# A change to a kernel

A Trainium2 kernel in raw Bass. Each change is traced through the code before it is run; then its result is given, and at the end why.

## The inputs

From the reference program:

~~~python
D_MODEL = 1024
BATCH = 1
SEQ = 512
DEPTH = 2
D_RNN = 1024
RNN_BLOCKS = 16
RNN_BLOCK = D_RNN // RNN_BLOCKS
CONV_WIDTH = 4
LRU_C = 8.0
N_HEADS = 16
QK_NOPE = 64
QK_ROPE = 32
V_HEAD = 64
Q_LORA = 384
KV_LORA = 256
ROPE_THETA = 10000.0
Q_BLOCK = 128
D_MIX = N_HEADS * V_HEAD
IN_WIDTH = 2 * D_RNN + Q_LORA + KV_LORA + QK_ROPE + 2 * D_MIX
D_FF = 3 * D_MODEL
FFN_CONV_WIDTH = 3
ALPHA = (2 * DEPTH) ** 0.25
BETA = (8 * DEPTH) ** -0.25
EPS = 1e-6
NEG_INF = -1e30
HY_WIDTH = D_MODEL // 4
HY_GROUPS = 4
ATT_WIDTH = D_MODEL // 2
ATT_HEADS = 4
ATT_HEAD_DIM = ATT_WIDTH // (2 * ATT_HEADS)
POOL_WINDOWS = (2, 4, 8, 16)
POOL_WIDTH = D_MODEL - HY_WIDTH - ATT_WIDTH
POOL_GROUP = POOL_WIDTH // len(POOL_WINDOWS)
IN_WIDTH_2 = 3 * HY_WIDTH + 3 * ATT_WIDTH + POOL_WIDTH
ROPE_THETA_2 = 500000.0
ROPE_DIM = ATT_HEAD_DIM // 4
HY_EMB = 33
HY_BANDS = (HY_EMB - 1) // 2
HY_FILTER_HIDDEN = 64
HY_DECAY_TARGET = 1e-2
HY_FAST_DECAY = 0.3
HY_SLOW_DECAY = 1.5
HY_SHIFT = 0.0
def setup_inputs(seed=0):
    out = dict(first_inputs(seed))
    for name, value in second_inputs(seed + 1).items():
        if name != "x":
            out[name + "_2"] = value
    return out
def setup_inputs(seed=0):
    import zlib
    import numpy as np
    out = dict(_drawn_inputs(seed))
    spreads = {}
    factors = {'gx_b': 8.0,
     'ga_b': 27.099,
     'q_norm_g': 8.0,
     'kv_norm_g': 8.0,
     'ffn_conv_b': 3.672,
     'hy_conv_b_2': 3.948,
     'hy_fb1_2': 6.194,
     'hy_freq1_2': 5.392,
     'hy_fb2_2': 4.656,
     'hy_freq2_2': 5.101,
     'att_lq1_2': 7.924,
     'att_lk1_2': 5.522,
     'att_lk2_2': 11.13,
     'att_subln_g_2': 3.466,
     'pool_b_2': 7.706,
     'pool_scale_2': 4.454,
     'moe_bgc_2': 7.952,
     'moe_bgf_2': 25.298,
     'ple_bg_2': 26.165,
     'att_lq2_2': 4.401}
    for name, (base, spread) in spreads.items():
        noise = np.random.default_rng([zlib.crc32(name.encode()), seed]).standard_normal(out[name].shape)
        drawn = base * np.exp(spread * noise) if base else spread * noise
        out[name] = jnp.asarray(drawn.astype(out[name].dtype))
    for name, factor in factors.items():
        out[name] = (out[name] * factor).astype(out[name].dtype)
    return out
~~~

## The kernel

This version passes the check below. Parts that the changes do not touch are left out, as marked.

~~~python
from contextlib import ExitStack
import numpy as np
import concourse.bass as bass
from concourse import mybir
F32 = mybir.dt.float32
F32R = mybir.dt.float32r
I32 = mybir.dt.int32
ALU = mybir.AluOpType
ACT = mybir.ActivationFunctionType
AXX = mybir.AxisListType.X
ds = bass.ds
P = 128
S = 512
D = 1024
DEPTH = 2
HEAD = 1
C8 = D // P
# ... lines 18 to 22 left out
FC = FF // P
SCALE1 = float((NOPE + ROPE) ** -0.5)
EPS1 = 1e-6
PAIRS = HEADS // 2
# ... lines 27 to 59 left out
    at, out = 0, {}
# ... lines 61 to 70 left out
        self.sem, self.n, self.off = sem, 0, 0
# ... lines 72 to 92 left out
    def at(self, name, kb, shape, dt=F32):
        size = int(np.prod(shape[1:])) * 4
        off = self.base + int(kb * 1024)
        assert off + size <= self.end, (name, off + size - self.end)
        return self.nc.alloc_sbuf_tensor_at(name, shape, dt, offset=off)
class Shared:
    def __init__(self, nc, mem, ps):
        self.ps = ps
        self.xh = mem.at("xh", 0, [P, C8, S], F32R)
        self.xl = mem.at("xl", 16, [P, C8, S], F32R)
        self.ring = mem.at("ring", 32, [P, RAW, 8 * P])
        self.wh = mem.at("wh", 48, [P, SPLIT, 8, P], F32R)
        self.wl = mem.at("wl", 56, [P, SPLIT, 8, P], F32R)
# ... lines 106 to 114 left out
def split_unit(g, nc, sem, sh, slot, split_slot, n, apart=None):
    g.sem_inc(sem["w_turn"], 1)
    raw = sh.ring[:, slot, :]
    hi, lo = (t.rearrange("p a b -> p (a b)") for t in apart or (sh.wh[:, split_slot, :, :], sh.wl[:, split_slot, :, :]))
    nc.gpsimd.tensor_scalar(hi, raw, 1.0, 0.0, ALU.mult, ALU.add).then_inc(sem["w_hi"], 1)
    g.wait_ge(sem["w_hi"], n + 1)
    nc.gpsimd.tensor_tensor(lo, raw, hi, ALU.subtract).then_inc(sem["w_split"], 1)
def stream_units(sp, sem, ring, d_w, first, start, stop):
    u = start
    while u < stop:
        turns = (stop - u) // RAW
        if u % RAW or not turns:
            sp.wait_ge(sem["w_split"], u + 1)
# ... lines 128 to 130 left out
        with sp.Fori(0, turns) as i:
            for j in range(RAW):
                sp.wait_ge(sem["w_split"], i * RAW + (u + j + 1))
                load_unit(sp, sem, ring, d_w, j, i * RAW + (first + u + j + RAW))
        u += turns * RAW
def split_units(g, nc, sem, sh, start, stop):
    def split(n, arrived, slot, split_slot):
        if arrived is not None:
            g.wait_ge(sem[f"w_in{slot}"], arrived)
        g.wait_ge(sem["unit_done"], n + 1)
# ... lines 141 to 160 left out
def three(nc, out, wh, wl, xh, xl, first, last, **kw):
    nc.tensor.matmul(out, wh, xh, start=first, stop=False, **kw)
    nc.tensor.matmul(out, wh, xl, start=False, stop=False, **kw)
    return nc.tensor.matmul(out, wl, xh, start=False, stop=last, **kw)
def unit_products(pe, nc, sem, sh, xh, xl, bank, n, parity, first=True, last=True, ready=None, order=range(8), apart=None):
    pe.wait_ge(sem["w_split"], n + 1)
    wh, wl = apart or (sh.wh[:, parity, :, :], sh.wl[:, parity, :, :])
    for k in order:
        if ready is not None and k in ready:
            pe.wait_ge(sem[ready[k][0]], ready[k][1])
        mm = three(nc, bank, wh[:, k, :], wl[:, k, :], xh[:, k, :], xl[:, k, :],
# ... lines 172 to 186 stand in the diff
    return at
def shifted_norm(nc, sem, sh, r, z0, x0, t0, ident, ones_c, ones_d, eps, eps_copy, gain, shift, sqb, sqa, za, tk, of_x):
    ps, z, xh, xl = sh.ps, sh.z, sh.xh, sh.xl
    ps_shift, ps_res, ps_acc, ps_sum, ps_sq = ps[:, 4, :], ps[:, 5, :], ps[:, 6, :], ps[:, 7, :], ps[:, 4, :]
# ... lines 191 to 193 left out
    class Tensor:
        def first_mean(self, pe):
            pe.wait_ge(sem["z_ready"], z0 + 1)
            nc.tensor.matmul(ps_shift, ones_c, z[:, 0, :], start=True, stop=True).then_inc(sem["shift_mm"], 1)
        def sums(self, pe, filling=lambda step: None):
# ... lines 199 to 209 left out
            pe.wait_ge(sem["z_ready"], z0 + C8)
# ... lines 211 to 221 left out
    class Vector:
        def before(self, dve, do, m):
# ... lines 224 to 229 left out
            V.scalar_tensor_tensor(z[:, m, :], xl[:, m, :], ALPHA, ps_res, ALU.mult, ALU.add).then_inc(sem["t_taken"], 1)
# ... lines 231 to 233 left out
        def add(self, dve, do, m, bank):
            V = nc.vector
            if of_x and m < 2:
                V.scalar_tensor_tensor(z[:, m, :], z[:, m, :], ALPHA, bank, ALU.mult, ALU.add).then_inc(sem["z_ready"], 1)
            else:
                V.tensor_tensor(z[:, m, :], z[:, m, :], bank, ALU.add).then_inc(sem["z_ready"], 1)
            dve.wait_ge(sem["z_ready"], z0 + m + 1)
# ... lines 241 to 246 left out
            elif m == 2:
                do(V.tensor_tensor(ps_acc, za, z[:, m, :], ALU.add))
            elif m == C8 - 2:
                V.tensor_tensor(za, z[:, m, :], ps_acc, ALU.add).then_inc(sem["za_ready"], 1)
            elif 2 < m < C8 - 2:
# ... lines 252 to 277 left out
    class Scalar:
        def residual(self, act, m):
            if m:
                act.wait_ge(sem["t_taken"], t0 + m)
            nc.scalar.activation(ps_res, xh[:, m, :], ACT.Copy, scale=ALPHA).then_inc(sem["t_ready"], 1)
        def root_there(self, act):
            nc.scalar.activation(eps_copy, eps, ACT.Sqrt).then_inc(sem["sqrt_there"], 1)
        def squares(self, act, m):
            if m < 2:
                act.wait_ge(sem["zs_ready"], 2 * r + m + 1)
            else:
                act.wait_ge(sem["z_ready"], z0 + m + 1)
                act.wait_ge(sem["sq_acc"], r * (C8 - 2) + (m - 2 if m > 2 else 1))
            nc.scalar.activation(sqb[:, m % 2, :], z[:, m, :], ACT.Square).then_inc(sem["sq_part"], 1)
        def root(self, act):
            act.wait_ge(sem["var_ready"], r + 1)
            nc.scalar.activation(std, var, ACT.Sqrt, bias=eps).then_inc(sem["std_there"], 1)
# ... lines 295 to 301 stand in the diff
            if m:
                g.wait_ge(sem["sq_part"], r * C8 + m + 1)
            if m == 1:
                nc.gpsimd.tensor_tensor(sqa, sqb[:, 0, :], sqb[:, 1, :], ALU.add).then_inc(sem["sq_acc"], 1)
# ... lines 306 to 308 left out
        def low_parts(self, g):
            for k in range(C8):
                g.wait_ge(sem["xa_ready"], x0 + k + 1)
                nc.gpsimd.tensor_tensor(xl[:, k, :], z[:, k, :], xh[:, k, :], ALU.subtract).then_inc(sem["x_ready"], 1)
    return Tensor(), Vector(), Scalar(), Pool()
def entry_sums(nc, sem, sh, r, x0, ident, ones_d, bias, shift_b, eps, sqb, sqa, tk):
    ps, z = sh.ps, sh.z
    ps_bias, ps_sums, ps_sq, ps_sq7, ps_delta = ps[:, 7, 256:256 + C8], ps[:, 1, 0:4 * C8], ps[:, 3, 0:4], ps[:, 2, 0:4], ps[:, 4, :]
    delta, square, var, std, rstd, part = (tk[:, n, :] for n in range(6))
    class Tensor:
        def mean_bias(self, pe):
            nc.tensor.matmul(ps_bias, ones_d, bias, start=True, stop=True).then_inc(sem["bias_mm"], 1)
        def sums(self, pe):
# ... lines 322 to 325 left out
            for k in range(C8):
                pe.wait_ge(sem["xa_ready"], x0 + k + 1)
# ... lines 328 to 336 left out
    class Vector:
        def shift(self, dve, do):
            V = nc.vector
            dve.wait_ge(sem["bias_mm"], 1)
            do(V.reduce_sum(part[:, 0:1], ps_bias, AXX))
            do(V.tensor_scalar(shift_b, bias, part[:, 0:1], None, ALU.subtract))
# ... lines 343 to 354 left out
    class Scalar:
        def rows(self, act, gain, zn):
            def square(k):
                act.wait_ge(sem["xa_ready"], x0 + k + 1)
# ... lines 359 to 361 left out
            for k in range(C8 + 1):
                if k < C8:
                    act.wait_ge(sem["zn_ready"], zn + k + 1)
                    nc.scalar.activation(z[:, k, :], z[:, k, :], ACT.Identity, scale=gain(k), bias=shift_b[:, k:k + 1]
                                         ).then_inc(sem["xa_ready"], 1)
# ... lines 367 to 369 left out
            nc.scalar.activation(std, var, ACT.Sqrt, bias=eps).then_inc(sem["std_there"], 1)
# ... lines 371 to 380 left out
def entry_norm(nc, sem, sh, ident, par, g0, b0, tk):
    ps, z, xh, xl = sh.ps, sh.z, sh.xh, sh.xl
# ... lines 383 to 388 left out
        V = nc.vector
# ... lines 390 to 393 left out
            V.tensor_tensor(z[:, k, :], z[:, k, :], ps_rstd, ALU.mult).then_inc(sem["in_rows"], 1)
            if k + 2 < C8:
                do(V.tensor_tensor(z[:, k + 2, :], z[:, k + 2, :], ps_delta, ALU.subtract))
    def scalar(act):
# ... lines 398 to 411 stand in the diff
def reduce_angle(dve, nc, step, r, ang, n):
    step.step(dve, nc.vector.tensor_scalar(n, ang, 1.0 / TWO_PI, MAGIC, ALU.mult, ALU.add))
    step.step(dve, nc.vector.tensor_scalar(n, n, -MAGIC, None, ALU.add))
    step.step(dve, nc.vector.scalar_tensor_tensor(r, n, -PI2_A, ang, ALU.mult, ALU.add))
# ... lines 416 to 418 left out
def first_block(nc, mem, sh, d_x, d_pos, d_cst, d_w, d_gw, d_par, d_par2):
    with ExitStack() as ctx:
        ps, xh, xl = sh.ps, sh.xh, sh.xl
        at = mem.at
# ... lines 423 to 458 left out
        sqa = at("sqa", 180, [P, S])
        za = at("za", 182, [P, S])
        ones_c = at("ones_c", 203.1875, [P, P])
# ... lines 462 to 468 stand in the diff
                 "kpe_ready", "dve_step", "ang_ready", "sin_ready", "abs_ready", "expl_ready", "lru_ready", "half_ready",
                 "gate_mm", "gate_sig", "a_ready", "th_ready", "w1_ready", "m2_ready", "mu_ready", "g_ready", "rnn_done",
                 "v_mm", "v_ready", "q_mm", "k_mm", "qn_ready", "qr_ready", "k_ready", "s_mm", "nmax_ready", "p_ready",
                 "t_mm", "pt_ready", "pn_ready", "y_mm", "y_taken", "merged", "gb_sig", "ga_sig",
                 "ff_tap", "ff_conv", "ff_gelu", "ff_done", "bias_mm"])
        sem, sem_range = sems(nc, ctx, names)
# ... lines 475 to 478 left out
        def col(layer, name, k=0):
            return one(pars[layer], k + PAR1[name][0])
# ... lines 481 to 502 left out
        norms = [shifted_norm(nc, sem, sh, 2 * layer + n, (2 * layer + n) * C8, (2 * layer + n) * C8, layer * C8, ident, ones_c[:, :],
                              ones_d[:, :], eps[:, 3:4], eps[:, 2:3],
                              lambda k, layer=layer, n=n: col(layer, f"ln{n + 1}_g", k), lambda k, layer=layer, n=n: col(layer, f"ln{n + 1}_b", k),
# ... lines 506 to 510 left out
        with nc.Block() as block:
            @block.sync
            def _(sp):
# ... lines 514 to 531 left out
                for layer in range(DEPTH):
                    at = counts(layer, PER1)
                    gates_from = U_X // 2
                    if layer:
                        stream_units(sp, sem, sh.ring, d_w, 0, layer * U1, layer * U1 + gates_from)
                        sp.wait_ge(sem["x_ready"], at("x_ready", 0))
# ... lines 538 to 550 left out
            def _(g):
# ... lines 552 to 560 left out
                g.wait_ge(sem["w_split"], 1)
                nc.gpsimd.tensor_tensor(lo, raw, hi, ALU.subtract).then_inc(sem["w_split"], 1)
# ... lines 563 to 583 left out
            def _(pe):
                pe.sem_inc(sem["unit_done"], SPLIT)
                for layer in range(DEPTH):
                    at = counts(layer, PER1)
                    def unit(bank, n, parity, xh=sh.xh, xl=sh.xl, **kw):
                        unit_products(pe, nc, sem, sh, xh, xl, bank, at("w_split", n), parity, **kw)
                    if layer:
                        two_units(pe, nc, sem, sh, xh, xl, (ps[:, 0, :], ps[:, 1, :]), layer * U1, 0, at("x_ready", -C8))
                    for u in range(2 if layer else 0, U_X):
                        if u >= 4:
                            pe.wait_ge(sem["lat_evac"], at("lat_evac", u - 3))
                        unit(ps[:, u % 4, :], u, u % 2, apart=apart_x if layer and u == 2 else None,
                             ready=None if layer or u else {k: ("first_xl", k + 1) for k in range(C8)})
# ... lines 597 to 610 left out
                    def values(c):
                        n = U_V + c
                        pe.wait_ge(sem["w_split"], at("w_split", n + 1))
                        for t in range(4):
# ... lines 615 to 619 left out
                            for k in range(KVC):
                                wh, wl = (w[:, n % 2, 4 * k:4 * k + 4, :].rearrange("p a b -> p (a b)") for w in (sh.wh, sh.wl))
                                mm = three(nc, ps[:, v_bank(t), :], lat_h[:, k, tok], lat_l[:, k, tok], wh, wl,
                                           k == 0, k == KVC - 1)
                            mm.then_inc(sem["unit_done" if t == 3 else "v_mm"], 1)
# ... lines 625 to 641 left out
                    def project_q(pp, half, bank):
# ... lines 643 to 646 left out
                        mm.then_inc(sem["unit_done" if half else "q_mm"], 1)
# ... lines 648 to 653 left out
                    def half_gate(bank, n, half):
                        if half == 0:
                            pe.wait_ge(sem["w_split"], at("w_split", n + 1))
# ... lines 657 to 659 left out
                        if half:
                            mm.then_inc(sem["unit_done"], 1)
# ... lines 662 to 685 left out
                    def weigh(p):
                        pe.wait_ge(sem["pt_ready"], at("pt_ready", 6 * p + 6))
                        for j in range(4):
                            for i in range(2):
                                h = 2 * p + i
                                mm = nc.tensor.matmul(ps[64 * i:64 * i + 64, 5, j * P:S], vals[:, j, h * VH:h * VH + VH],
                                                      pt[:, i, PT_KEYS[j]:PT_KEYS[j] + (4 - j) * P], start=(j == 0), stop=(j == 3),
                                                      skip_group_check=True)
                        mm.then_inc(sem["y_mm"], 1)
                    def project_early(p):
                        n = qk_unit(p + 1)
                        pe.wait_ge(sem["w_split"], at("w_split", n + 1))
# ... lines 698 to 711 left out
                    pe.wait_ge(sem["w_split"], at("w_split", U_QK0 + 1))
# ... lines 713 to 756 left out
                    for m in range(C8):
                        if m >= 4:
                            pe.wait_ge(sem["z_ready"], at("z_ready", m - 3))
                        unit(ps[:, m % 4, :], U_OUT + m, m % 2, merged_h, merged_l,
                             ready={C8 - 1: ("merged", at("merged", PAIRS))} if m == 0 else None)
# ... lines 762 to 769 left out
                    two_units(pe, nc, sem, sh, xh, xl, (ps[:, 0, :], ps[:, 1, :]), at("w_split", U_UP), U_UP % 2, at("x_ready", 0))
# ... lines 771 to 778 left out
                            pe.wait_ge(sem["z_ready"], at("z_ready", C8 + m - 3))
# ... lines 780 to 793 left out
            def _(act):
# ... lines 795 to 803 left out
                for layer in range(DEPTH):
# ... lines 805 to 808 left out
                        act.wait_ge(sem["unit_done"], at("unit_done", SPLIT + u + 1))
# ... lines 810 to 833 left out
                    for m in range(C8):
                        act.wait_ge(sem["unit_done"], at("unit_done", SPLIT + U_X + m + 1))
                        nc.scalar.activation(rnn_in[:, m, :], ps[:, x_bank(m), :], ACT.Identity, scale=col(layer, "conv_w", 3 * C8 + m),
                                             bias=col(layer, "conv_b", m)).then_inc(sem["x_tap"], 1)
                        if m == 0:
                            for n, (bank, width) in enumerate(((4, KVC * P), (5, QC * P))):
                                act.wait_ge(sem["lat_mm"], at("lat_mm", n + 1))
                                nc.scalar.activation(stat[:, n, :], ps[:, bank, :], ACT.Sqrt, scale=float(D) / width,
                                                     bias=eps[:, 3:4]).then_inc(sem["lat_std"], 1)
# ... lines 843 to 852 left out
                                act.wait_ge(sem["unit_done"], at("unit_done", SPLIT + U_V + c + 1))
# ... lines 854 to 861 left out
                        act.wait_ge(sem["unit_done"], at("unit_done", SPLIT + g_unit(m) + 1))
# ... lines 863 to 865 left out
                            act.wait_ge(sem["unit_done"], at("unit_done", SPLIT + qk_unit(h // 2) + 1))
# ... lines 867 to 905 left out
                        act.wait_ge(sem["unit_done"], at("unit_done", SPLIT + gate_unit(p, 0) + 1))
                        nc.scalar.activation(tb[:, :], ps[:, 6, :], ACT.Tanh, scale=0.5).then_inc(sem["gb_sig"], 1)
                        evac_pt(h + 1)
                        act.wait_ge(sem["unit_done"], at("unit_done", SPLIT + gate_unit(p, 1) + 1))
# ... lines 910 to 920 left out
                    with act.Fori(0, FC // 4) as i:
                        for j in range(4):
                            f = i * 4 + j
                            act.wait_ge(sem["ff_done"], at("ff_done", HEAD + (f - 1 if j else f)))
                            for half in range(2):
                                act.wait_ge(sem["unit_done"], at("unit_done", SPLIT + f * 2 + (U_UP + half + 1)))
                                nc.scalar.activation(taps[:, j % 2, half, :], ps[:, 2 * j + half, :], ACT.Identity,
                                                     scale=col(layer, "ffw", f + (2 * 2 * FC + half * FC)),
                                                     bias=col(layer, "ffb", f + half * FC)).then_inc(sem["ff_tap"], 1)
# ... lines 930 to 942 left out
            def _(dve):
# ... lines 944 to 947 left out
                nc.vector.tensor_tensor(sh.wl[:, 0, :, :].rearrange("p a b -> p (a b)"), sh.ring[:, 0, :],
                                        sh.wh[:, 0, :, :].rearrange("p a b -> p (a b)"), ALU.subtract).then_inc(sem["w_split"], 1)
                for k in range(C8):
                    dve.wait_ge(sem["first_xh"], k + 1)
                    nc.vector.tensor_tensor(xl[:, k, :], sh.z[:, k, :], xh[:, k, :], ALU.subtract).then_inc(sem["first_xl"], 1)
# ... lines 953 to 966 left out
                for layer in range(DEPTH):
# ... lines 968 to 1060 left out
                    def rotate_q(h, bank):
                        buf = h % 2
                        if buf:
                            dve.wait_ge(sem["unit_done"], at("unit_done", SPLIT + qk_unit(h // 2) + 1))
# ... lines 1065 to 1145 left out
                    def residual(norm, u0, per_tile, shift=None):
                        for m in range(C8):
                            if shift is not None and m == 4:
                                shift(dve, do)
                            norm.before(dve, do, m)
                            dve.wait_ge(sem["unit_done"], at("unit_done", SPLIT + u0 + (m + 1) * per_tile))
# ... lines 1152 to 1154 left out
                    with dve.Fori(0, FC // 4) as i:
                        step.enter(i, 4 * 5)
                        for j in range(4):
                            f = i * 4 + j
                            for half in range(2):
                                dve.wait_ge(sem["ff_tap"], at("ff_tap", f * 2 + half + 1))
                                for s in (1, 2):
                                    out = taps[:, j % 2, half, s:]
                                    ins = V.scalar_tensor_tensor(
                                        out, ps[:, 2 * j + half, 0:S - s], col(layer, "ffw", f + ((2 - s) * 2 * FC + half * FC)),
# ... lines 1165 to 1175 left out
                    residual(norms[2 * layer + 1][1], U_DOWN, DOWN_PER, entry[1].shift if layer == DEPTH - 1 else None)
# ... lines 1177 to 1207 left out
V_PLEG = V_OUT + C8
U2 = V_PLEG + C8
PLE_EARLY = 4
PAR2, NPAR2 = columns([("hw", 9 * HYC), ("hb", 3 * HYC), ("fb1", 1), ("fr1", 1), ("fb2", 1), ("fr2", 1),
                       ("bias", HYC), ("lq1", 1), ("lq2", 1), ("lk1", 1), ("lk2", 1), ("lam0", 1), ("lam1", 1),
                       ("sub_g", 1), ("pool_b", PC), ("pool_s", PC), ("in_g", C8), ("in_b", C8), ("ln1_g", C8),
# ... lines 1214 to 1216 left out
RT, NRT = columns([("tri", P), ("iota", P), ("base", EXPERTS), ("over", EXPERTS), ("tile", TILES), ("tok", 8),
                   ("spare", TILES - EXPERTS), ("first", 4)])
TAB, NTAB = columns([("z", S), ("win", 4 * HW), ("trig", 2 * S), ("icnt", PC * S)])
PADW = 8
# ... lines 1221 to 1227 stand in the diff
        "pool_y": PC, "poolm_mm": PC, "pool_done": PC, "vt_mm": HYC, "vt_hi": HYC, "vt_ready": HYC, "dft_mm": 3 * NG, "even_out": NF,
        "spec_evac": 2 * NF, "ys_ready": NG, "hy_done": HYC, "lam_prod": 1, "lam_mm": 1, "lam_exp": 1, "s_mm2": 4 * AHEADS,
        "nmax2": 4 * AHEADS, "p_ready2": 8 * AHEADS, "a_ready2": 4 * AHEADS, "t_mm2": 4 * AHEADS, "at_ready": 4 * AHEADS,
        "o_mm2": 4 * AHEADS, "o_sc": 4 * AHEADS, "o_sq": 4 * AHEADS, "o_std": AHEADS, "o_nrm": AHEADS, "ot_mm": AHEADS,
# ... lines 1232 to 1236 left out
        "zt_mm": 4, "zt_taken": 4, "tk_mean": 4, "tk_sq": 4, "tk_std": 4, "tk_norm": 4, "xt_mm": 8, "pg_sig": C8, "pp_done": C8, "pt_hi": 4, "pt_lo": 4,
# ... lines 1238 to 1241 left out
def second_block(nc, mem, sh, sems_before, d_cst, d_tab, d_w, first_unit, d_par, d_p, d_pw, d_rt, d_eu, d_ed, xrows, ypicks, out):
    with ExitStack() as ctx:
        ps, z, xh, xl = sh.ps, sh.z, sh.xh, sh.xl
# ... lines 1245 to 1254 left out
        stacks = [tuple(at_(f"st_{name}{h}", off, [P, S], F32R) for name, off in zip(("qa", "qb", "ka", "kb", "kl"), offs))
                  for h, offs in enumerate(((116, 118, 124, 126, 132), (120, 122, 138, 140, 134), (92, 100, 94, 102, 142), (96, 104, 116, 118, 132)))]
# ... lines 1257 to 1291 left out
        earlier = at_("earlier", 154.75, [P, 5 * EXPERTS])
# ... lines 1293 to 1338 left out
        sem, sem_range = sems(nc, ctx, names)
        def chunk(t, k):
            return t[:, k, :] if isinstance(k, int) else t[:, ds(k, 1), :]
        def col(name, k=0, n=1, rows=P):
            at_ = PAR2[name][0] + k
            return par[0:rows, at_:at_ + n]
# ... lines 1345 to 1363 left out
        LAST_FIRST = (6, 7, 0, 1, 2, 3, 4, 5)
        entry = entry_norm(nc, sem, sh, sh.cst[:, 0:P], par, PAR2["in_g"][0], PAR2["in_b"][0], tk1)
# ... lines 1366 to 1369 left out
        with nc.Block() as block:
            @block.sync
            def _(sp):
                for layer in range(DEPTH):
                    at = counts(layer, PER2)
                    if layer == 0:
                        sp.sem_inc(sem["par_in2"], 16)
                    a, w = TAB["z"]
                    sp.dma_start(emb[:, :], d_tab[:, a:a + w]).then_inc(sem["tab_in"], 16)
                    a, w = TAB["icnt"]
                    sp.dma_start(icnt[:, :, :], d_tab[:, a:a + w].rearrange("p (a n) -> p a n", a=PC)).then_inc(sem["tab_in"], 16)
# ... lines 1381 to 1392 left out
                    stream_units(sp, sem, sh.ring, d_w, first_unit, layer * U2, layer * U2 + V_OUT + 2)
                    sp.wait_ge(sem["s_mm2"], at("s_mm2", 4 * AHEADS))
                    load_ple(early_p[:, :, :], early_w[:, :, :].rearrange("p a b -> p (a b)"), 0)
                    stream_units(sp, sem, sh.ring, d_w, first_unit, layer * U2 + V_OUT + 2, layer * U2 + V_PLEG)
                    sp.wait_ge(sem["unit_done"], at("unit_done", SPLIT + V_PLEG))
# ... lines 1398 to 1404 left out
                    stream_units(sp, sem, sh.ring, d_w, first_unit, layer * U2 + V_PLEG, min(layer * U2 + U2, DEPTH * U2 - RAW))
# ... lines 1406 to 1411 left out
                    if layer + 1 < DEPTH:
                        sp.dma_start(par[:, :], d_par[layer + 1:layer + 2].rearrange("a p n -> p (a n)")).then_inc(sem["par_in2"], 16)
# ... lines 1414 to 1426 left out
                for i, k in enumerate(LAST_FIRST):
                    done = "x_ready" if i % 2 else "xa_ready"
                    sp.wait_ge(sem[done], DEPTH * PER2[done] + i // 2 + 1)
# ... lines 1430 to 1432 left out
            def _(g):
                step = Count(sem["pool_step"])
                g.sem_inc(sem["w_split"], SPLIT + 1)
# ... lines 1436 to 1438 left out
                for layer in range(DEPTH):
# ... lines 1440 to 1454 left out
                    def fold(q):
                        G = nc.gpsimd
                        for part in range(2):
                            up, down = yfull[q][:, part, 0, :], yfull[q][:, part, 1, :]
                            for parity in range(2):
                                G.tensor_tensor(folded[:, 2 * part + parity, :], up, down, ALU.subtract if part != parity else ALU.add
# ... lines 1461 to 1467 left out
                    u0 = layer * U2
# ... lines 1469 to 1485 left out
                    split_units(g, nc, sem, sh, u0 + V_PLEG + SPLIT, u0 + U2)
# ... lines 1487 to 1519 left out
                    for j in range(TILES):
                        if layer + 1 < DEPTH and j in NEXT_AT:
                            n = u0 + U2 + NEXT_AT.index(j)
# ... lines 1523 to 1530 left out
                        if j:
                            scatter_rows(j - 1)
                    scatter_rows(TILES - 1)
# ... lines 1534 to 1539 stand in the diff
                    g.wait_ge(sem[f"es_up{n}"], DEPTH * PER2[f"es_up{n}"])
                    g.wait_ge(sem[f"es_dn{n}"], DEPTH * PER2[f"es_dn{n}"])
                nc.gpsimd.dma_reset(sem_range)
            @block.tensor
            def _(pe):
                pe.sem_inc(sem["unit_done"], SPLIT)
                for layer in range(DEPTH):
                    at = counts(layer, PER2)
                    T = nc.tensor
                    def unit(bank, n, parity, rh=xh, rl=xl, **kw):
                        unit_products(pe, nc, sem, sh, rh, rl, bank, at("w_split", n), parity, **kw)
# ... lines 1551 to 1554 left out
                    two_units(pe, nc, sem, sh, xh, xl, (ps[:, 6, :], ps[:, 7, :]), at("w_split", V_POOL), 0, at("x_ready", 0),
                              **({"order": LAST_FIRST, "at_first": 2} if layer else {}))
                    def filters(t):
                        if t >= 2:
                            pe.wait_ge(sem["kf_win"], at("kf_win", t - 1))
                        T.matmul(ps[:, 6 + t % 2, :], hid[0:FH, 1, tokens(t)], col("fw3", 0, 2 * HW, FH),
                                 start=True, stop=True).then_inc(sem["filt_mm"], 1)
                    for n in range(2 * AC):
# ... lines 1563 to 1565 left out
                        if n == 0:
                            pe.wait_ge(sem["par_in2"], at("par_in2", 16))
                            pe.wait_ge(sem["tab_in"], at("tab_in", 32))
                            pe.wait_ge(sem["pool_in"], at("pool_in", PC))
                            T.matmul(ps[0:FH, 6, :], col("fw1", 0, FH, FEMB), emb[0:FEMB, :],
# ... lines 1571 to 1575 left out
                        if n == 3:
                            pe.wait_ge(sem["sine"], at("sine", 1))
                            pe.wait_ge(sem["lam_exp"], at("lam_exp", 1))
                            T.matmul(ps[0:FH, 7, :], col("fw2", 0, FH, FH), hid[0:FH, 0, :], start=True, stop=True
# ... lines 1580 to 1585 left out
                    for q in range(AC):
# ... lines 1587 to 1589 left out
                        pe.wait_ge(sem["w_split"], at("w_split", n + 1))
                        for kk in range(2):
                            k = 2 * q + kk
                            for t in range(4):
                                tok = slice(t * P, t * P + P)
                                mm = three(nc, ps[:, t, :], xh[:, k, tok], xl[:, k, tok], flat(sh.wh, n, kk), flat(sh.wl, n, kk),
                                           k == 0, k == 7, skip_group_check=True)
                        mm.then_inc(sem["unit_done"], 1)
# ... lines 1598 to 1613 left out
                    def spectra(n):
                        q, part, parity = n // 4, n // 2 % 2, n % 2
# ... lines 1616 to 1619 left out
                        if n % 4 == 0:
                            pe.wait_ge(sem["w_split"], at("w_split", u + 1))
# ... lines 1622 to 1624 left out
                        for half in range(2):
                            b_, t = 4 * part + 2 * parity + half, 2 * parity + half
                            mm = three(nc, ps[:, 6 + parity, :], sh.wh[:, u % 2, b_, :], sh.wl[:, u % 2, b_, :],
                                       rhs3_h[:, t, cols], rhs3_l[:, t, cols], half == 0, half == 1)
                        mm.then_inc(sem["unit_done" if n % 4 == 3 else "dft_mm"], 1)
                    def inverse(q):
# ... lines 1631 to 1634 left out
                        pe.wait_ge(sem["w_split"], at("w_split", n + 1))
                        for i in range(NF):
                            row = i // 2 * NF + 2 * q + i % 2
                            wh, wl = (w[:, n % 2, 2 * i:2 * i + 2, :].rearrange("p a b -> p (a b)") for w in (sh.wh, sh.wl))
# ... lines 1639 to 1642 left out
                        mm.then_inc(sem["unit_done"], 1)
# ... lines 1644 to 1719 left out
                    def out_pair(chunks, units=(0, 1)):
                        for m in units:
# ... lines 1722 to 1724 left out
                            if k == mix_order[-1]:
                                mm.then_inc(sem["unit_done"], 1)
                    pe.wait_ge(sem["att_done"], at("att_done", AHEADS - 1))
                    for m in range(2):
                        pe.wait_ge(sem["w_split"], at("w_split", V_OUT + m + 1))
# ... lines 1730 to 1737 left out
                    for m in range(2, C8):
                        if m >= 4:
                            pe.wait_ge(sem["z_ready"], at("z_ready", C8 + m - 3))
# ... lines 1741 to 1755 left out
                    two_units(pe, nc, sem, sh, xh, xl, (ps[:, 0, :], ps[:, 1, :]), at("w_split", V_PLEG), V_PLEG % 2, at("x_ready", C8))
                    pe.wait_ge(sem["router_ready"], at("router_ready", 1))
                    pe.wait_ge(sem["xa_ready"], at("xa_ready", 2 * C8))
# ... lines 1759 to 1871 left out
                    for c in range(4):
                        pe.wait_ge(sem["tk_norm"], at("tk_norm", c + 1))
                        for i, k in enumerate(LAST_FIRST):
                            mm = T.transpose(ps[:, k, c * P:c * P + P], yg[:, 2 * c, k * P:k * P + P], ident)
                            if i % 4 == 3:
                                mm.then_inc(sem["xt_mm"], 1)
            @block.scalar
            def _(act):
                for layer in range(DEPTH):
# ... lines 1881 to 1884 left out
                    act.wait_ge(sem["x_ready"], at("x_ready", C8))
# ... lines 1886 to 1889 left out
                    def hy_tile(j):
                        u = HY_ORDER[j]
                        act.wait_ge(sem["unit_done"], at("unit_done", SPLIT + hy_unit(j) + 1))
# ... lines 1893 to 1898 left out
                    for n in range(PC):
                        act.wait_ge(sem["unit_done"], at("unit_done", SPLIT + V_POOL + n + 1))
                        A(pool[:, n, PADW:PADW + S], ps[:, 6 + n, :], ACT.Copy).then_inc(sem["pool_in"], 1)
                    for n in range(2 * AC):
                        act.wait_ge(sem["unit_done"], at("unit_done", SPLIT + V_QK + n + 1))
                        A(qk[:, n, :], ps[:, n % 4, :], ACT.Copy, scale=0.125 if n < AC else 1.0).then_inc(sem["proj_evac2"], 1)
# ... lines 1905 to 1928 left out
                    act.wait_ge(sem["unit_done"], at("unit_done", SPLIT + V_V + AC))
# ... lines 1930 to 1940 left out
                    def expo(n):
# ... lines 1942 to 1944 left out
                        for c in range(2):
                            A(pexp[:, n % 2, c, :], ps[:, 2 * (n % 2) + c, :], ACT.Exp,
                              bias=small[:, n % 2, 2 + c:3 + c], accum_out=small[:, n % 2, 4 + c:5 + c]
# ... lines 1948 to 1953 left out
                    def head_out(n):
# ... lines 1955 to 1959 left out
                        A(osb[:, h % 2, b, :], ps[:, 5, 0:P], ACT.Copy, scale=r).then_inc(sem["o_sc"], 1)
# ... lines 1961 to 1966 left out
                        if n == 3:
                            act.wait_ge(sem["norm_raw"], at("norm_raw", 1))
                            A(lamt[:, 6:8], lamt[:, 6:8], ACT.Sqrt, bias=eps[:, 1:2]).then_inc(sem["norm_std"], 1)
# ... lines 1970 to 1992 left out
                    for m in range(C8):
# ... lines 1994 to 1996 left out
                        if m == 2:
                            act.wait_ge(sem["p_in"], at("p_in", 32))
                            A(early_ph[:, :, :], early_p[:, :, :], ACT.Copy, scale=0.5).then_inc(sem["pt_hi"], 1)
# ... lines 2000 to 2009 left out
                    A(pT_h[:, :, :], pT[:, :, :], ACT.Copy, scale=0.5).then_inc(sem["pt_hi"], 1)
# ... lines 2011 to 2019 left out
                    for m in range(C8):
                        act.wait_ge(sem["unit_done"], at("unit_done", SPLIT + V_PLEG + m + 1))
# ... lines 2022 to 2024 left out
                        A(to, ps[:, m % 4, :], ACT.Tanh, scale=0.5, bias=half_b[:, m:m + 1]).then_inc(sem["pg_sig"], 1)
# ... lines 2026 to 2075 left out
                    for c in range(4):
                        act.wait_ge(sem["tk_mean"], at("tk_mean", c + 1))
                        A(yg[:, 2 * c + 1, :], yg[:, 2 * c, :], ACT.Square, bias=tk[:, 1, c:c + 1], accum_out=tk[:, 2, c:c + 1]
                          ).then_inc(sem["tk_sq"], 1)
                        act.wait_ge(sem["tk_sq"], at("tk_sq", c + 1))
                        A(tk[:, 3, c:c + 1], tk[:, 2, c:c + 1], ACT.Sqrt, scale=1.0 / D, bias=eps[:, 0:1]).then_inc(sem["tk_std"], 1)
                    if layer + 1 < DEPTH:
                        act.wait_ge(sem["par_in2"], at("par_in2", 32))
                    for i, k in enumerate(LAST_FIRST):
                        if i % 4 == 0:
# ... lines 2086 to 2095 stand in the diff
                step = Count(sem["dve_step2"])
                dve.sem_inc(sem["z_ready"], C8)
                for layer in range(DEPTH):
                    at = counts(layer, PER2)
# ... lines 2100 to 2111 left out
                    dve.wait_ge(sem["par_in2"], at("par_in2", 16))
                    V.tensor_tensor(lamt[:, 0:2], col("lq1", 0, 2), col("lk1", 0, 2), ALU.mult).then_inc(sem["lam_prod"], 1)
                    def angles(n, bank):
                        dve.wait_ge(sem["f_mm"], at("f_mm", n + 1))
                        r, a, k = hid[0:FH, n, :], tmp[0:FH, 0, :], tmp[0:FH, 1, :]
                        do(V.tensor_scalar(a, ps[0:FH, bank, :], col(f"fb{n + 1}", 0, 1, FH), col(f"fr{n + 1}", 0, 1, FH),
# ... lines 2118 to 2120 left out
                    def hy_taps(j):
# ... lines 2122 to 2124 left out
                        do(V.scalar_tensor_tensor(hy[:, u, 1:], bank[:, 0:S - 1], col("hw", u), hy[:, u, 1:], ALU.mult, ALU.add))
                        V.scalar_tensor_tensor(hy[:, u, 0:S - 1], bank[:, 1:], col("hw", 6 * HYC + u), hy[:, u, 0:S - 1],
# ... lines 2127 to 2145 left out
                    dve.wait_ge(sem["tab_in"], at("tab_in", 32))
# ... lines 2147 to 2223 left out
                    def spectra_out(m):
                        q, part = m // 2, m % 2
                        if part:
                            dve.wait_ge(sem["unit_done"], at("unit_done", SPLIT + V_DFT + q + 1))
# ... lines 2228 to 2247 left out
                    def hyena_out():
                        dve.wait_ge(sem["att_done"], at("att_done", AHEADS - 1))
                        dve.wait_ge(sem["unit_done"], at("unit_done", SPLIT + V_OUT))
                        for c in range(HYC):
                            do(V.tensor_scalar(tmp[:, c, :], hy[:, 4 + c, :], col("bias", c), None, ALU.mult))
# ... lines 2253 to 2301 left out
                    for m in range(C8):
# ... lines 2303 to 2309 left out
                        dve.wait_ge(sem["unit_done"], at("unit_done", SPLIT + V_OUT + m + 1))
                        norm.add(dve, do, m, ps[:, (m + 2) % 4, :])
                    norm.normalise(dve, do)
                    V.tensor_scalar(half_b[:, :], col("ple_b", 0, C8), 0.5, None, ALU.mult).then_inc(sem["half_ready2"], 1)
# ... lines 2314 to 2364 left out
                    E = EXPERTS
# ... lines 2366 to 2385 left out
                    more, upto, shift = rsc[:, 3, 0:E], rsc[:, 3, E:2 * E], rsc[:, 3, 2 * E:3 * E]
# ... lines 2387 to 2501 left out
                    for c in range(4):
                        pick_rows(c)
                        row_sum(c)
# ... lines 2505 to 2517 stand in the diff
    with ExitStack() as ctx:
        ps = ctx.enter_context(nc.psum_tensor("ps", [P, 8, S], F32))
        mem = Memory(nc)
        sh = Shared(nc, mem, ps)
# ... lines 2522 to 2537 left out
def _first_layout(a):
    out = {}
    w1, gw, par = [], [], []
    for l in range(DEPTH):
# ... lines 2542 to 2549 left out
        order = [w_in[:, kv0:r0], tile, w_in[:, q0:kv0], w_in[:, 0:D]]
        gate_a, gate_b = _units(w_in[:, ga0:gb0]), _units(w_in[:, gb0:])
        w1.append(_units(np.concatenate(order, 1)))
# ... lines 2553 to 2558 left out
        for p in range(PAIRS):
# ... lines 2560 to 2563 left out
            for n, g in enumerate(("gx_w", "ga_w")):
# ... lines 2565 to 2598 left out
    both = np.stack([np.cos(ang), np.sin(ang)]).reshape(2, 2, P, 2, NG, P)
# ... lines 2600 to 2704 left out
~~~

## The check

Each version is built for the chip and then run in the instruction-level simulator with its race detector on. The run must end, and the outputs must be finite and agree with the reference within bounds. A version can fail by a data race, a semaphore race, a deadlock, NaN or inf, wrong values, a read of memory that it has not written, or a refusal by the build. The simulator fills memory that was never written with NaN and refuses most reads of bytes that still belong to an earlier tile.

## Change 1, to the kernel above

~~~diff
--- before.py
+++ after.py
@@ -172,15 +172,27 @@
                    first and k == order[0], last and k == order[-1])
     mm.then_inc(sem["unit_done"], 1)
 def two_units(pe, nc, sem, sh, xh, xl, banks, n, parity, ready, order=tuple(range(C8)), at_first=1):
+    def high_rows(i, k):
+        pe.wait_ge(sem["xh_ready"], ready + max(i + 1, at_first))
+        if i == 0 and at_first > 1:
+            pe.wait_ge(sem["xa_ready"], ready + at_first)
+        for j in range(2):
+            u = (parity + j) % 2
+            nc.tensor.matmul(banks[j], sh.wh[:, u, k, :], xh[:, k, :], start=i == 0, stop=False, skip_group_check=True)
+            nc.tensor.matmul(banks[j], sh.wl[:, u, k, :], xh[:, k, :], start=False, stop=False, skip_group_check=True)
+    def low_rows(i, k):
+        pe.wait_ge(sem["x_ready"], ready + i + 1)
+        for j in range(2):
+            u = (parity + j) % 2
+            mm = nc.tensor.matmul(banks[j], sh.wh[:, u, k, :], xl[:, k, :], start=False, stop=i == C8 - 1, skip_group_check=True)
+            if i == C8 - 1:
+                mm.then_inc(sem["unit_done"], 1)
     pe.wait_ge(sem["w_split"], n + 2)
     for i, k in enumerate(order):
-        pe.wait_ge(sem["x_ready"], ready + max(i + 1, at_first))
-        for j in range(2):
-            u = (parity + j) % 2
-            mm = three(nc, banks[j], sh.wh[:, u, k, :], sh.wl[:, u, k, :], xh[:, k, :], xl[:, k, :],
-                       i == 0, i == C8 - 1, skip_group_check=True)
-            if i == C8 - 1:
-                mm.then_inc(sem["unit_done"], 1)
+        high_rows(i, k)
+        if i:
+            low_rows(i - 1, order[i - 1])
+    low_rows(C8 - 1, order[-1])
 def counts(layer, per_layer):
     def at(name, value):
         return value + layer * per_layer[name]
@@ -295,7 +307,7 @@
         def normalise(self, act):
             for k in range(C8):
                 act.wait_ge(sem["zn_ready"], r * C8 + k + 1)
-                nc.scalar.activation(xh[:, k, :], z[:, k, :], ACT.Identity, scale=gain(k), bias=shift(k))
+                nc.scalar.activation(xh[:, k, :], z[:, k, :], ACT.Identity, scale=gain(k), bias=shift(k)).then_inc(sem["xh_ready"], 1)
                 nc.scalar.activation(z[:, k, :], z[:, k, :], ACT.Identity, scale=gain(k), bias=shift(k)).then_inc(sem["xa_ready"], 1)
     class Pool:
         def add_squares(self, g, m):
@@ -398,14 +410,14 @@
         for k in range(C8):
             act.wait_ge(sem["in_rows"], k + 1)
             g, b = par[:, g0 + k:g0 + k + 1], par[:, b0 + k:b0 + k + 1]
-            nc.scalar.activation(xh[:, k, :], z[:, k, :], ACT.Identity, scale=g, bias=b)
+            nc.scalar.activation(xh[:, k, :], z[:, k, :], ACT.Identity, scale=g, bias=b).then_inc(sem["xh_ready"], 1)
             nc.scalar.activation(z[:, k, :], z[:, k, :], ACT.Identity, scale=g, bias=b).then_inc(sem["xa_ready"], 1)
     def pool(g):
         for k in range(C8):
             g.wait_ge(sem["xa_ready"], k + 1)
             nc.gpsimd.tensor_tensor(xl[:, k, :], z[:, k, :], xh[:, k, :], ALU.subtract).then_inc(sem["x_ready"], 1)
     return tensor, vector, scalar, pool
-LN_SEMS = ["z_ready", "sqrt_there", "xa_ready", "x_ready"]
+LN_SEMS = ["z_ready", "sqrt_there", "xa_ready", "xh_ready", "x_ready"]
 SHIFT_SEMS = ["shift_mm", "zs_ready", "t_ready", "t_taken", "sq_part", "sq_acc", "za_ready", "sum_part", "sum_mm", "sqs_part", "sqs_mm", "delta_ready", "var_ready",
               "std_there", "rstd_there", "delta_mm", "rstd_mm", "zn_ready"]
 STREAM_SEMS = [f"w_in{j}" for j in range(RAW)] + ["w_turn", "w_hi", "w_split", "unit_done"]
@@ -462,7 +474,7 @@
         apart_x = (at("apart_xh", 80, [P, C8, P], F32R)[:, :, :], at("apart_xl", 84, [P, C8, P], F32R)[:, :, :])
         apart_up = (at("apart_uh", 192, [P, C8, P], F32R)[:, :, :], at("apart_ul", 196, [P, C8, P], F32R)[:, :, :])
         kvraw, krope, qraw = lat[:, 0:KVC, :], lat[:, KVC, :], lat[:, KVC + 1:, :]
-        names = (STREAM_SEMS + SHIFT_SEMS + ["z_ready", "x_ready", "xa_ready", "sqrt_there",
+        names = (STREAM_SEMS + SHIFT_SEMS + ["z_ready", "x_ready", "xa_ready", "xh_ready", "sqrt_there",
                  "gw_in", "par_in", "cst_in", "pos_in", "first_in0", "first_in1", "first_in2", "first_in3", "first_hi0", "first_hi1",
                  "first_xh", "first_xl", "consts", "x_in0", "x_in1", "x_in2", "x_in3",
                  "lat_evac", "x_tap", "conv_ready", "lat_sq", "lat_add", "lat_mm", "lat_std", "lat_rstd", "lat_ready",
@@ -1221,7 +1233,7 @@
 HALVES = list(range(8, 16)) + list(range(8)) + list(range(16, 32))
 def turns_of(n, k, of):
     return len(range(k, n, of))
-PER2 = {"w_split": U2, "unit_done": U2, "z_ready": C8, "x_ready": 2 * C8, "xa_ready": 2 * C8, "par_in2": 16, "tab_in": 32,
+PER2 = {"w_split": U2, "unit_done": U2, "z_ready": C8, "x_ready": 2 * C8, "xa_ready": 2 * C8, "xh_ready": 2 * C8, "par_in2": 16, "tab_in": 32,
         "trig_in": 32, "p_in": 64, "pq_mm": C8, "pq_evac": PLE_EARLY, "rt_in": 16, "proj_evac2": 2 * AC, "cos_done": 2 * AC, "ot_taken": AHEADS, "hy_tap": 3 * HYC, "hy_ready": 3 * HYC, "hy_v": HYC,
         "f_mm": 2, "angle": 2, "sine": 2, "filt_mm": 4, "kf_win": 4, "kf_done": 2, "sqk": 1,
         "norm_mm": 1, "norm_raw": 1, "norm_std": 1, "qk_ready": 2 * AC, "st_hi": AHEADS, "st_lo": AHEADS, "v_ready2": 4, "pool_in": PC, "pool_zero": 1,
@@ -1534,6 +1546,10 @@
                     if layer + 1 < DEPTH:
                         g.wait_ge(sem["dn_mm"], at("dn_mm", TILES))
                         split_apart(g, nc, sem, sh, u0 + U2 + SPLIT, apart)
+                        for i, k in enumerate(LAST_FIRST):
+                            g.wait_ge(sem["xa_ready"], at("xa_ready", 2 * C8 + i + 1))
+                            g.wait_ge(sem["xh_ready"], at("xh_ready", 2 * C8 + i + 1))
+                            nc.gpsimd.tensor_tensor(xl[:, k, :], z[:, k, :], xh[:, k, :], ALU.subtract).then_inc(sem["x_ready"], 1)
                 for n in range(2):
                     g.wait_ge(sem[f"xg_in{n}"], DEPTH * PER2[f"xg_in{n}"])
                     g.wait_ge(sem[f"y_out{n}"], DEPTH * PER2[f"y_out{n}"])
@@ -2086,10 +2102,9 @@
                             act.wait_ge(sem["xt_mm"], at("xt_mm", 7 + i // 4))
                         if layer + 1 < DEPTH:
                             g_, b_ = col("in_g", k), col("in_b", k)
-                            A(xh[:, k, :], ps[:, k, :], ACT.Identity, scale=g_, bias=b_)
-                        else:
+                            A(xh[:, k, :], ps[:, k, :], ACT.Identity, scale=g_, bias=b_).then_inc(sem["xh_ready"], 1)
+                        elif i % 2 == 0:
                             g_, b_ = con("out_g", k, 1), con("out_b", k, 1)
-                        if layer + 1 < DEPTH or i % 2 == 0:
                             A(z[:, k, :], ps[:, k, :], ACT.Identity, scale=g_, bias=b_).then_inc(sem["xa_ready"], 1)
             @block.vector
             def _(dve):
@@ -2505,13 +2520,15 @@
                         if c:
                             row_norm(c - 1)
                     row_norm(3)
+                    if layer + 1 < DEPTH:
+                        dve.wait_ge(sem["par_in2"], at("par_in2", 32))
                     for i, k in enumerate(LAST_FIRST):
+                        if i % 4 == (0 if layer + 1 < DEPTH else 1):
+                            dve.wait_ge(sem["xt_mm"], at("xt_mm", 7 + i // 4))
                         if layer + 1 < DEPTH:
-                            dve.wait_ge(sem["xa_ready"], at("xa_ready", 2 * C8 + i + 1))
-                            V.tensor_tensor(xl[:, k, :], z[:, k, :], xh[:, k, :], ALU.subtract).then_inc(sem["x_ready"], 1)
+                            V.tensor_scalar(z[:, k, :], ps[:, k, :], col("in_g", k), col("in_b", k), ALU.mult, ALU.add
+                                            ).then_inc(sem["xa_ready"], 1)
                         elif i % 2:
-                            if i % 4 == 1:
-                                dve.wait_ge(sem["xt_mm"], at("xt_mm", 7 + i // 4))
                             V.tensor_scalar(z[:, k, :], ps[:, k, :], con("out_g", k, 1), con("out_b", k, 1), ALU.mult, ALU.add
                                             ).then_inc(sem["x_ready"], 1)
 def build(nc, d, out):
~~~

### Trace

1. The hunks in order.
- `two_units`: each k is split into `high_rows` (wh·xh, wl·xh, after `xh_ready`, plus `xa_ready` when `at_first > 1`) and `low_rows` (wh·xl, after `x_ready`), one chunk behind.
- `normalise` and `entry_norm.scalar`: the xh write now increments `xh_ready`.
- `LN_SEMS`, the first block's `names`, and `PER2` gain `xh_ready` (2·C8 = 16 per layer).
- Pool, end of a non-last layer: eight xl subtractions incrementing `x_ready`.
- Scalar tail: non-last layer writes only xh from `ps[:, k, :]`; last layer still writes even i.
- Vector tail: non-last layer writes z from `ps[:, k, :]` with `in_g`, `in_b`, incrementing `xa_ready`; last layer keeps odd i.

2. Loop of `two_units`, order 0..7. Issue: high 0, high 1, low 0, high 2, low 1, ..., high 7, low 6, low 7. Per bank, `start` is true only at high 0's wh product; wl at high 0 has start=False and adds. In all there are 24 products per bank, as before. `stop` and `unit_done` fall in `low_rows(7)`, j=0 then j=1: two increments, the last reads of each slot's weights. With `LAST_FIRST`, `order[i - 1]` gives 6 for i=1 and `order[-1]` is 5: all chunks covered once. The sum is complete.

3. Does `ready`, computed from `x_ready`, fit `xh_ready` in the first block? Norm 2·layer+n makes 8 of each. Layer 0, up units: ready 0, xh 1..8. Layer 1, first units: `at("x_ready", -C8)` = 16−8 = 8, norm 1 gives 9..16. Layer 1 up: 16, norm 2 gives 17..24. The last norm goes through `entry_sums.rows`, whose printed writes touch z and std but not xh, and no later `two_units` in that block waits for it. Counts agree.

4. Second block. Layer 0: `entry_norm` gives xh 1..8; the norm gives 9..16, used with ready `at("x_ready", C8)` = 8. Tail: ACT gives xh 17..24, DVE gives xa 17..24, Pool gives x 17..24; Pool waits `at("xh_ready", 2 * C8 + i + 1)` = 17+i. Layer 1: ready 16, first wait 18 on both xh and xa, then 18, 19, up to 24. Its norm brings each to 32, where the closing sp waits start: 32+1 on xa (ACT, even i) and on x (DVE, odd i). These still match.

5. Is `xh_ready` created in the second block? The line building its names is left out. The name stands in both `LN_SEMS` and `PER2`, side by side with `x_ready`, so either source gives it. One more semaphore; the total cannot be formed.

6. Does `high_rows` start over a PSUM bank still in use? Layer 1 writes banks 6 and 7, the first two of `LAST_FIRST`. Both hold transposed rows now read by two engines. Waits of 18 on `xh_ready` and 18 on `xa_ready` cover ACT's and DVE's reads of both. Banks 0 to 5 are written only by later units, after `low_rows(7)` has waited `x_ready` 24; Pool gives that only after xa 24 and xh 24. In the other calls banks 0 and 1 belonged to residual units, and `xh_ready` follows `zn_ready`, which follows every `z_ready` add. Ordered.

7. In `entry_norm` with banks 6 and 7 at layer 0, its bank choices are left out. DVE still reads `ps_rstd` for later k when chunk 0 is ready, and the old version already started its products at that stage, so a clash on those banks would not be new.

8. New DVE write of z. Previously ACT wrote it. Old readers include PE transposes and the Pool's `low_parts`. DVE waits `xt_mm`, a PE increment after all earlier PE work (matmuls complete in program order), and PE had waited `x_ready` and `xa_ready` of the norm. ACT's earlier work precedes `tk_std` of c=3, which the row norm needs before `tk_norm`. The DVE lines doing so are left out, but PE waits `tk_norm` 4. Ordered.

9. New Pool write of xl. Old readers are PE products and DVE work; Pool waits xa 17+i from DVE, itself behind `xt_mm`. Its inputs z and xh are each waited for explicitly. Pool touches SBUF only, so the bar on PSUM is no obstacle. Different partitions per core are not crossed.

10. Parameters. DVE reads `col("in_g", k)` from par of the next layer: `par_in2` is 16 from `sem_inc` plus 16 from the DMA = 32, the value it waits for. The two pointer scalars share fp32; one PSUM tensor input and an SBUF output are legal. The wait for `xt_mm` is at i=0 (7) and i=4 (8), since `i % 4 == 0`; in the last layer at i=1 (7) and i=5 (8), as before.

11. Deadlock by Pool's place? Pool has already issued `scatter_rows(TILES - 1)`, behind `y_lo` and `y_hi`, and `split_apart`, behind `dn_mm` and arrived weights. DVE's z depends on rows picked after the scatter, not on later Pool work. PE in layer 1 needs Pool's xl, which precedes Pool's next-layer work. No cycle in the printed lines.

12. Semaphore orders. `xa_ready` changes hands: ACT 1..16, DVE 17..24, ACT 25 on. DVE's 17 lies behind `xt_mm`, behind PE's wait for xa 16; ACT's 25 lies behind `zn_ready` of layer 1. `x_ready`: Pool makes 1..32, DVE the final four. No mixed increments.

13. Do ACT and DVE collide on a bank? At i=0 both are released by `xt_mm` 7 and both read `ps[:, 6, :]`; nothing orders them, and the same holds for each k. The Trainium skill's PSUM page says two engines on one bank and quadrant collide, reads against reads included, so on the chip this is a real hazard. Whether the simulator's detector reports two reads is not shown. No bytes are changed by either. In the passing code, `rotate_q` on DVE and an ACT branch both wait for the same `unit_done` of `qk_unit(h // 2)`, which suggests both engines evacuate one product together; the ACT read itself is left out.

14. Values. z is now multiply then add on DVE, xh the ACT affine rounded; xl = z − xh absorbs the difference, so xh + xl still represents z closely.

15. Weighing. Counts, operands and byte hazards all close. The riskiest new access is the unordered ACT and DVE read of one bank; the following PE write there is closed by the paired `xh_ready` and `xa_ready` waits. If the detector counts two reads as a conflict, the failure would be B; otherwise a pass is expected, and it is the likelier forecast.

Verdict before the run: it passes the check (chance of passing: 73 in 100).

### Result

The version failed with a data race.

~~~text
PsumBankConflict: PSUM bank conflict (core 0): Activation READ(ps) and the earlier DVE READ(ps) both use PSUM bank 6, partitions 0-31, and nothing orders them: the earlier instruction is DVE instruction #1976 and engine Activation is only synchronized with DVE instructions through #1975.
Prior Instruction I-21931 : DVE TensorScalarPtr wait:S[xt_mm]>=7 out=[dt.float32@z_54_set+3072:[[4096, 128], [1, 512]]] in=[dt.float32@ps_set+3072:[[4096, 128], [1, 512]], dt.float32@par2_55_set+47:[[1157, 128], [1, 1]], dt.float32@par2_55_set+55:[[1157, 128], [1, 1]]] op0=AluOpType.mult reverse0=False op1=AluOpType.add reverse1=False apply_transpose=False is_tensor_scalar_addr=False is_scalar_tensor_tensor=False is_tensor_tensor_scan=False negate_second_output=False  update:S[xa_ready]++1
Current Instruction I-19804 : ACT Activation wait:S[xt_mm]>=7 out=[dt.float32r@xh_49_set+3072:[[4096, 128], [1, 512]]] in=[dt.float32@ps_set+3072:[[4096, 128], [1, 512]], dt.float32@par2_55_set+55:[[1157, 128], [1, 1]], dt.float32@par2_55_set+47:[[1157, 128], [1, 1]], 0] func=ActivationFunctionType.Identity  update:S[xh_ready]++1
~~~

## Trying a fix

Step 13 found it. In the message, DVE #1976 is the z write and the Activation is the xh write; both wait only for `xt_mm` 7 and read bank 6. ACT must wait for DVE's `xa_ready` 17+i before each read, since banks 7 and 0 to 5 share the slip.

~~~diff
--- before.py
+++ after.py
@@ -2103,4 +2103,5 @@
                         if layer + 1 < DEPTH:
                             g_, b_ = col("in_g", k), col("in_b", k)
+                            act.wait_ge(sem["xa_ready"], at("xa_ready", 2 * C8 + i + 1))
                             A(xh[:, k, :], ps[:, k, :], ACT.Identity, scale=g_, bias=b_).then_inc(sem["xh_ready"], 1)
                         elif i % 2 == 0:
~~~

DVE makes `xa_ready` 17 to 24, one per bank in `LAST_FIRST` order, so each ACT read follows DVE's read of that bank; DVE may meanwhile read another bank. The DVE tail waits only for `xt_mm` and `par_in2`, so no cycle appears, and no count changes. ACT's own next increment, 25, comes after these waits. The remaining risk is a second fault hidden behind the first, in left-out lines. Chance of passing: 85 in 100.

The patched version passed the check.

The run confirms that the wait closes the conflict at every bank of this tail; the patched version was not run on a chip. It cures the fault and keeps the split of the writes, but gives up the two engines' overlap on one bank: ACT now trails DVE. "both wait only for `xt_mm` 7" is not exact: both also wait for `par_in2` 32, which orders neither read against the other.

## Why change 1 failed

A wait that two readers share orders each behind the producer, and neither behind the other. By the Trainium skill's PSUM page, accesses of two engines to one bank and quadrant at the same time collide, reads against reads included, and colliding readers mostly get wrong data. Before the change, Scalar alone read these banks in the non-last layer's tail, for both xh and z, so no two engines' reads could meet there.

The trace in hindsight. Step 13 found the exact pair, then discounted it because it was not shown whether the detector reports two reads. The PSUM page that it cited counts reads against reads as a collision, so a failure was the better forecast from what it had.

"No bytes are changed by either" is true of PSUM but gives no safety to what the readers receive. The comparison with `rotate_q` rested on a Scalar read that is not printed, so it was no evidence of a tolerated overlap.

The printed code held a better contrast: in the last layer Scalar takes even i and Vector odd i, hence different banks. Step 15 rightly named the unordered read pair as the riskiest new access, and yet it forecast a pass, although no wait between the two readers had been found. The patched version adds that wait alone.

To carry over. When a change lets two engines access one PSUM bank and quadrant, look for an order between the two accesses themselves, by a direct wait or through other engines; a common producer wait gives none, and reads that meet there collide as well as writes.
